# Transformer block: modulated norm, three attention branches, gated mixing, output projection, feed-forward

A Trainium2 kernel in Tile, and a series of changes to it. Each change is traced through the code, then its result is given.

The kernel keeps 256 tokens on chip and streams weights from HBM in `NB`-column blocks; each weight is split into a high and a low float32r part, and `mm3` sums three products in PSUM. `first_chunks` normalises the first chunks of x and starts the input projection under `in_order`, which chains the PE, Activation and DVE instructions of its block each in traced order. Most modulation columns are loaded and reduced on DVE by generators in `bg` and `after`, which `tick` advances between products. Most SBUF tiles come from the pool `slot` with one buffer per tag, so a new tile on a tag waits until the readers of the former one are done. PSUM is shared by two four-bank tags, `acc` and `misc`, and Tile derives the semaphores from the recorded reads and writes.

## The inputs

The reference program's inputs, by name, type and shape:

~~~text
x: float32 [1, 256, 2048]
c: float32 [1, 2048]
w_ada: float32 [1, 2048, 12288]
b_ada: float32 [1, 12288]
norm1_gain: float32 [1, 2048]
norm2_gain: float32 [1, 2048]
w_in: float32 [1, 2048, 13840]
sb_q_gain: float32 [1, 128]
sb_k_gain: float32 [1, 128]
dil_q_gain: float32 [1, 128]
dil_k_gain: float32 [1, 128]
w_gla_a: float32 [1, 16, 512]
b_gla_a: float32 [1, 512]
gla_out_gain: float32 [1, 256]
w_br_sb: float32 [1, 768, 2048]
w_br_dil: float32 [1, 256, 2048]
w_br_gla: float32 [1, 1024, 2048]
w_out: float32 [1, 2048, 2048]
w_ffn_in: float32 [1, 2048, 11264]
w_ffn_out: float32 [1, 5632, 2048]
~~~

## The kernel

This version passes the check below. Parts that the changes do not touch are left out, as marked.

~~~python
from contextlib import ExitStack, contextmanager, nullcontext
import numpy as np
import concourse.bass as bass
import concourse.tile as tile
from concourse import mybir
from concourse.masks import make_identity
from concourse._compat import with_exitstack
F32 = mybir.dt.float32
F32R = mybir.dt.float32r
U8 = mybir.dt.uint8
AF = mybir.ActivationFunctionType
ALU = mybir.AluOpType
AX = mybir.AxisListType
P = 128
T = 256
NT = T // P
D = 2048
KC = D // P
DFF = 5632
NB = 512
EPS = 1e-6
COL_A = 7680
COL_G = 7696
BLK_G = COL_A // 512
N_SB = 6
N_DIL = 6
N_GLA = 4
SEG_SHIFT1, SEG_SCALE1, SEG_GATE1, SEG_SHIFT2, SEG_SCALE2, SEG_GATE2 = range(6)
RATE_IN, RATE_MID, RATE_GATES, RATE_PAIRS, RATE_Y, RATE_LAST = 0.7, 0.6, 0.6, (0.25, 0.2, 0.2), 0.55, 0.75
RATES_OP, RATES_FFN = (0.9, 0.7, 0.0), (0.75, 0.9, 0.7, 0.6)
LOOK = 3
DEFER = 4
AHEAD = 4000
WARM = (8, 2, 2, 2, 2, 3)
BADA = 58
RATE_FIRST = 0.7
BLOCKS_X, BLOCKS_Y, BLOCKS_Z = (1, 2, 3, 4), (5, 6, 7, 8), (9, 10, 11, 12, 0)
TWO = 3
VISITS = ((BLOCKS_X, 1, 4, 4, 5), (BLOCKS_Z, 1, 5, 5, 7), (BLOCKS_Y, 3, 7, 7, 9), (BLOCKS_X, 4, 9, 9, 11),
          (BLOCKS_Y, 7, 11, 11, 13), (BLOCKS_Z, 5, 10, 13, 16))
LAST = {b: (k0, KC) for bs, k0 in ((BLOCKS_X, 9), (BLOCKS_Y, 11), (BLOCKS_Z, 10)) for b in bs}
GLA_LEVELS = (1, 2, 4, 8, 16, 32, 64)
NFF = 11
N2_AT = (10, 11)
FAST = range(2, 11)
OUT_UNITS = (4, 5, 6, 3)
OUT_A = tuple((p, 0) for p in range(8)) + tuple(x for i in range(6) for x in ((8 + i, 1), (14 + i, 0))) + ((20, 0), (21, 0))
OUT_B = ((0, 0), (1, 0)) + tuple(x for a, b in zip((8, 9, 10, 11, 12, 13, 6, 7), (2, 3, 4, 5, 14, 15, 16, 17)) for x in ((a, 1), (b, 0)))
PAIRS = ((0, 0), (1, 0), (5, 1), (2, 0), (6, 1), (7, 1), (3, 0), (4, 0))
# ... lines 50 to 52 left out
FOUR = (2, 3, 5, 6, 8)
RANK = 16
ROW_N1, ROW_N2, ROW_SBQ, ROW_SBK, ROW_DILQ, ROW_DILK, ROW_GB, ROW_GG = 16, 32, 48, 49, 50, 51, 52, 56
def shape_constants():
# ... lines 57 to 63 left out
    for window, dil in ((128, 1), (512, 4), (2048, 16)):
        ok = (delta >= 0) & (delta % dil == 0) & (delta <= window)
        dist.append(np.where(ok, delta, 1e30).astype(np.float32))
    dist = np.stack(dist, axis=1)
    masks = []
    for lv in GLA_LEVELS:
        seg = (i[:, None] // (2 * lv)) == (i[None, :] // (2 * lv))
        masks.append(seg & ((i[:, None] // lv) % 2 == 0) & ((i[None, :] // lv) % 2 == 1))
    masks.append(i[:, None] == i[None, :])
    masks = np.stack(masks, axis=1).astype(np.float32)
    return {"k_low": low, "k_bias": bias, "k_dist": dist, "k_lvl": masks}
@with_exitstack
def trunk(ctx: ExitStack, tc: tile.TileContext, I, out):
    nc = tc.nc
    const = ctx.enter_context(tc.tile_pool(name="const", bufs=1))
    slot = ctx.enter_context(tc.tile_pool(name="slot", bufs=1))
    wp = ctx.enter_context(tc.tile_pool(name="wp", bufs=4))
    sp = ctx.enter_context(tc.tile_pool(name="sp", bufs=3))
    away = ctx.enter_context(tc.tile_pool(name="away", bufs=1, space=bass.MemoryType.DRAM))
    psa = ctx.enter_context(tc.tile_pool(name="psa", bufs=4, space=bass.MemoryType.PSUM))
    psm = ctx.enter_context(tc.tile_pool(name="psm", bufs=4, space=bass.MemoryType.PSUM))
    uid = [0]
    def nm(base):
        uid[0] += 1
        return f"{base}_{uid[0]}"
    def S(tag, shape, dtype=F32):
        return slot.tile(shape, dtype, tag=tag, name=nm(tag))
    def small(shape, dtype=F32, bufs=8):
        return sp.tile(shape, dtype, tag="tiny", name=nm("tiny"), bufs=bufs)
    def scr(shape, dtype=F32):
        return sp.tile(shape, dtype, tag="scr", name=nm("scr"))
    def acc_bank(shape=None):
        return psa.tile(shape or [P, NB], F32, tag="acc", name=nm("acc"))
    def misc_bank(shape):
        return psm.tile(shape, F32, tag="misc", name=nm("misc"))
    @contextmanager
    def prio(offset=AHEAD):
        with tc.high_priority(offset=offset):
            start = tc.cur_priority
            yield
            n = tc.cur_priority - start
        tc.cur_priority += n
# ... lines 106 to 109 left out
    def tick(n):
        state["due"] = state.get("due", 0.0) + n
        while state["due"] >= 1.0:
            state["due"] -= 1.0
            for work in (bg, after):
                if work and next(work[0], "end") == "end":
                    work.pop(0)
    def flush():
        while bg or after:
            tick(1)
    def raw_tile(more):
        i = state["raws"] = (state.get("raws", -1) + 1) % (4 + len(more))
        return S(more[i], [P, 2, NB]) if i < len(more) else wp.tile([P, 2, NB], F32, tag="raw", name=nm("raw"))
    def load_weights(src, k0, k1, b, spare=(), ahead=True, late=None):
        parts = []
        step, w = 2, NB
        with prio() if ahead else nullcontext():
            for ka in range(k0, k1, step):
# ... lines 128 to 134 left out
                else:
                    hi = wp.tile([P, step, w], F32R, tag="whi", name=nm("whi"), bufs=4)
                    lo = wp.tile([P, step, w], F32R, tag="wlo", name=nm("wlo"), bufs=4)
# ... lines 138 to 146 left out
    def mm3(ps, lh, ll, rh, rl, start, stop, seeded=False):
        nc.tensor.matmul(ps, lh, rh, start=start, stop=False, skip_group_check=seeded)
        nc.tensor.matmul(ps, lh, rl, start=False, stop=False, skip_group_check=seeded)
        state["mm"] = nc.tensor.matmul(ps, ll, rh, start=False, stop=stop, skip_group_check=seeded)
# ... lines 151 to 169 left out
    def sums_of(sf, h, a, b):
        (a0, b0), (a1, b1) = ((x[:, a, :], x[:, b, :]) for x in h)
        for dst, x, y, op in (
            (0, a1, b1, ALU.add), (2, a0, a1, ALU.subtract), (1, sf[:, 0], a0, ALU.subtract), (3, b0, sf[:, 1], ALU.subtract)
        ):
            nc.vector.tensor_tensor(sf[:, dst], x, y, op=op)
    def room(tags):
        if len(tags) == 1:
            hl = S(tags[0], [P, 2, 2, NB], F32R)
            return hl[:, 0], hl[:, 1]
        return (S(tag, [P, 2, NB], F32R) for tag in tags)
    def load_pair(src, p, b0, b1, fast, tags):
        def raw_at(b):
            raw = raw_tile(state.get("more_raws", ()))
            nc.sync.dma_start(raw, src[b, :, 2 * p : 2 * p + 2, :])
            return raw
        def sub(dst, x, y):
            chain = state.get("chain")
            with tc.issue_after(chain.ins) if chain is not None else nullcontext():
                done = nc.vector.tensor_tensor(dst, x, y, op=ALU.subtract)
            if "chain" in state:
                state["chain"] = done
            return done
        def split(src):
# ... lines 194 to 198 left out
            else:
                hi = wp.tile([P, 2, NB], F32R, tag="whi", name=nm("whi"), bufs=4)
                lo = wp.tile([P, 2, NB], F32R, tag="wlo", name=nm("wlo"), bufs=4)
# ... lines 202 to 218 left out
    def fast_products(src, b0, b1, order, at, sums, own, other, tags, hooks={}, more=False, look=None):
        ws, splits = [], []
        def load(n):
            while len(ws) < min(n, len(order)):
                ws.append(load_pair(src, order[len(ws)][0], b0, b1, order[len(ws)][1], tags))
                splits.append(state["split"])
# ... lines 225 to 231 left out
        add = lambda dst, x: nc.vector.tensor_tensor(dst, dst, x, op=ALU.add)
        def merge(half):
            with prio(soon):
                add(o[0][half], (first, third)[half])
                add(o[1][half], u[:, 1 - half])
# ... lines 237 to 275 left out
        for half in range(2):
            if end <= last_fast + 2 + half:
                merge(half)
        return o
    def split_from_psum(hi, lo, ps):
        nc.scalar.copy(hi, ps)
        nc.vector.tensor_tensor(lo, ps, hi.bitcast(F32), op=ALU.subtract)
    ident = const.tile([P, P], F32, name="ident")
    make_identity(nc, ident)
    made = next(i for i in reversed(nc.cur_bb.bb.instructions) if i.engine == mybir.EngineType.Pool)
    eps_c = const.tile([P, 3], F32, name="eps_c")
    nc.vector.memset(eps_c[:, 2:3], 1.0)
    ones_r = const.tile([P, P], F32R, name="ones_r")
# ... lines 289 to 293 left out
    vec = const.tile([P, BADA + 6 * KC], F32, name="vec")
    pick = const.tile([P, KC], F32R, name="pick")
    nc.vector.tensor_tensor(pick, ident[:, :KC], ident[:, KC : 2 * KC], op=ALU.add)
    def spread(v, quarters, tag, first=False):
        t = S(tag, [P, 2, P], F32R)
        hl, vT = t[:, 0, :], t[:, 1, :]
        nc.vector.memset(hl.bitcast(F32), 0.0)
        nc.vector.tensor_copy(hl[:, :KC], v)
        nc.vector.tensor_tensor(hl[:, KC : 2 * KC], v, hl[:, :KC].bitcast(F32), op=ALU.subtract)
        for _ in range(4 if tag == "T6" else 1):
            yield
        def behind():
            return nullcontext() if first else tc.issue_after(state["mm"].ins)
        ps = misc_bank([P, P])
        with behind():
            nc.tensor.transpose(ps, hl.bitcast(F32), ident)
        (nc.vector.tensor_copy if first else nc.scalar.copy)(vT, ps)
        yield
        for q, dst in enumerate(quarters):
            ps = misc_bank([P, NB])
            for j in range(4):
                k = 4 * q + j
                with behind():
                    state["spread"] = nc.tensor.matmul(
                        ps[:, j * P : (j + 1) * P], pick[:, k : k + 1].to_broadcast([P, P]), vT, start=True, stop=True
                    )
            if not first:
                nc.scalar.copy(dst, ps)
                yield
            else:
                state.setdefault("spreads", []).append((dst, ps))
    def rsqrt_parts(ss, inv_n, shape):
        v = small(shape)
# ... lines 327 to 334 left out
    def rsqrt(ss, inv_n, shape):
        v = small(shape)
        nc.vector.tensor_scalar(v, ss, inv_n, EPS, op0=ALU.mult, op1=ALU.add)
        y = small(shape)
        nc.scalar.activation(y, v, AF.Ln)
        nc.scalar.activation(y, y, AF.Exp, scale=-0.5)
        z = small(shape)
        nc.vector.tensor_mul(z, y, y)
        nc.vector.tensor_mul(z, z, v)
        nc.vector.tensor_scalar(z, z, -0.5, 1.5, op0=ALU.mult, op1=ALU.add)
        nc.vector.tensor_mul(y, y, z)
        return y
    cB = S("ada", [P, D])
    HALF = D // 2
    def columns_of(name):
        return const.tile([P, 2, KC], F32, name=name)
    def load_column(raw, seg, j, half, queue=nc.sync):
        o = (seg * KC + j) * P
        return queue.dma_start(raw, I["ada_t"][o : o + P, half * HALF : (half + 1) * HALF])
    def column_mac(v, seg, j, half, raw):
        o = BADA + seg * KC + j
        part = v[:, 0, j : j + 1]
        return nc.vector.tensor_tensor_reduce(
            out=raw, in0=raw, in1=cB[:, half * HALF : (half + 1) * HALF], scale=1.0,
            scalar=part if half else vec[:, o : o + 1], op0=ALU.mult, op1=ALU.add,
            accum_out=v[:, 1, j : j + 1] if half else part,
        )
    def scaled_gain(v, row, j0, j1):
        dst = v[:, 1, j0:j1]
        nc.vector.scalar_tensor_tensor(dst, dst, 1.0, vec[:, row + j0 : row + j1], op0=ALU.add, op1=ALU.mult)
    ADA_TAGS = ("T4", "T5", "OS0", "OS1", "OS2", "OD")
    FIRST_TAGS = ("OS0", "OS1", "OS2", "OD", "T4", "T5", "A5", "A6")
    queue = {}
    @contextmanager
    def in_order(engines=("PE", "Activation", "DVE")):
        traced = nc.cur_bb.bb.instructions
        n = len(traced)
        yield
        for i in traced[n:]:
            if i.engine.name in engines:
                if i.engine in queue:
                    tc.add_manual_dep(
                        i, queue[i.engine].name,
                        mybir.DependencyInfo(mybir.DependencyClass.NoSync, mybir.DependencyReason.DATA), reason="in_order",
                    )
                queue[i.engine] = i
    mod1 = {SEG_SHIFT1: columns_of("shift1"), SEG_SCALE1: columns_of("scale1")}
    def gains(k):
        return (mod1[seg][:, 1, k : k + 1] for seg in (SEG_SHIFT1, SEG_SCALE1))
    def chunk_macs(k, raws):
        for seg, raw in zip((SEG_SCALE1, SEG_SHIFT1), (raws[:2], raws[2:])):
            for half in range(2):
                column_mac(mod1[seg], seg, k, half, raw[half])
            if seg == SEG_SCALE1:
                scaled_gain(mod1[seg], ROW_N1, k, k + 1)
    def ada_chunks(k0, k1):
        count = 0
        for k in range(k0, k1):
            if k % 4 == 0:
                with tc.issue_after(state["split"].ins if "split" in state else queue[mybir.EngineType.DVE]):
                    normed(state["root"], k, k + 4)
            for seg in (SEG_SCALE1, SEG_SHIFT1):
                for half in range(2):
                    with prio():
                        raw = S(ADA_TAGS[count % len(ADA_TAGS)], [P, HALF])
                        load_column(raw, seg, k, half)
                        with tc.issue_after(queue[mybir.EngineType.DVE]):
                            column_mac(mod1[seg], seg, k, half, raw)
                    count += 1
                    if half and seg == SEG_SCALE1:
                        scaled_gain(mod1[seg], ROW_N1, k, k + 1)
                    if half and seg == SEG_SHIFT1:
                        make_h(k)
                    yield
    ring = {"tags": ("AR0", "AR1"), "n": 0}
    def araw(shape, dtype=F32):
        ring["n"] += 1
        return S(ring["tags"][ring["n"] % len(ring["tags"])], shape, dtype)
    macs = []
    def mac():
        v, seg, j, half, raw, done = macs.pop(0)
        with tc.issue_after(state["split"].ins):
            column_mac(v, seg, j, half, raw)
        if done is not None:
            after.append(done)
    def ada_segment_steps(v, seg, done):
        for j in range(KC):
            for half in range(2):
                while len(macs) >= len(ring["tags"]) - ring.get("spare", len(ring["tags"]) > 3):
                    mac()
                raw = araw([P, HALF])
                with prio():
                    load_column(raw, seg, j, half, nc.gpsimd)
                macs.append((v, seg, j, half, raw, done if (j, half) == (KC - 1, 1) else None))
                yield
    def last_macs():
        while macs:
            mac()
            yield
    xT = [S(f"T{j}", [P, 4, T]) for j in range(4)]
    def silu_of_c():
        c = vec[:, :KC]
        turned = small([P, KC])
        nc.scalar.activation(turned, c, AF.Exp, scale=-1.0)
        nc.vector.tensor_scalar(turned, turned, 1.0, None, op0=ALU.add)
        nc.vector.reciprocal(turned, turned)
        nc.vector.tensor_mul(turned, turned, c)
        return turned
# ... lines 443 to 466 left out
    def normed(r, k0, k1):
        x = xT[k0 // 4][:, k0 % 4 : (k1 - 1) % 4 + 1]
        nc.vector.tensor_tensor(x, x, r.unsqueeze(1).to_broadcast([P, k1 - k0, T]), op=ALU.mult)
    def keep_warm(n):
        ps = acc_bank()
        for _ in range(n):
            nc.tensor.matmul(ps, ones_r, wide, start=True, stop=True)
# ... lines 474 to 476 left out
    def make_h(k, early=False):
        sh, sc = gains(k)
        src = xT[k // 4][:, k % 4, :]
        hf = scr([P, T])
        hi = hT[0][k // 4][:, k % 4, :]
        nc.scalar.activation(hi, src, AF.Identity, bias=sh, scale=sc)
        if early:
            nc.vector.tensor_scalar(hf, src, sc, sh, op0=ALU.mult, op1=ALU.add)
        else:
            nc.scalar.activation(hf, src, AF.Identity, bias=sh, scale=sc)
        nc.vector.tensor_tensor(hT[1][k // 4][:, k % 4, :], hf, hi.bitcast(F32), op=ALU.subtract)
    def h_at(k, t):
        c = slice(t * P, (t + 1) * P)
        return hT[0][k // 4][:, k % 4, c], hT[1][k // 4][:, k % 4, c]
    w_in = I["w_in"]
    A = [None] * 13
    carried = []
    def proj_block(k0, k1, b, w=None, carry=False, steps=None, bank=acc_bank):
# ... lines 495 to 497 left out
        if seeded:
            with prio():
                for t in range(NT):
                    nc.scalar.copy(pss[t], A[b][:, t, :])
        block(pss, h_at, w_in, k0, k1, b, w=w, go_on=go_on or seeded, more=carry, seeded=seeded or go_on, steps=steps)
        if carry:
            carried.append(pss)
            return
        evict(b, pss)
    def evict(b, pss):
        with prio():
            if A[b] is None:
                A[b] = S(f"A{b}", [P, NT, NB])
            for t in range(NT):
                nc.scalar.copy(A[b][:, t, :], pss[t])
    def first_chunks():
        rows = [S(tag, [P, 4, 2 * P] if i < 4 else [P, HALF]) for i, tag in enumerate(FIRST_TAGS)]
        raws, parts = {}, {}
        def load_mods(k, which):
            for i in which:
                load_column(rows[4 * k + i], (SEG_SCALE1, SEG_SHIFT1)[i // 2], k, i % 2)
        def load_two(k, b, single=False):
            raw = raws[k, b] = wp.tile([P, 2, NB], F32, tag="raw", name=nm("raw"))
            for n in range(2) if single else (slice(0, 2),):
                if single:
                    nc.sync.dma_start(raw[:, n, :], w_in[b + n, :, k, :])
                else:
                    nc.sync.dma_start(raw, w_in[b : b + 2, :, k, :].rearrange("b p c -> p b c"))
        def load_one(k, b):
            raw = raws[k, b] = wp.tile([P, 2, NB], F32, tag="raw", name=nm("raw"))
            nc.sync.dma_start(raw[:, 0, :], w_in[b, :, k, :])
        def cast_one(k, b):
            hi = wp.tile([P, 2, NB], F32R, tag="whi", name=nm("whi"), bufs=4)
            lo = wp.tile([P, 2, NB], F32R, tag="wlo", name=nm("wlo"), bufs=4)
            nc.scalar.copy(hi[:, 0], raws[k, b][:, 0])
            parts[k, b] = hi[:, 0, :], lo[:, 0, :]
            parts[k, b, "lows"] = [
                lambda: nc.vector.tensor_tensor(lo[:, 0], raws[k, b][:, 0], hi[:, 0].bitcast(F32), op=ALU.subtract)
            ]
        def cast_two(k, b, single=False):
            hi = wp.tile([P, 2, NB], F32R, tag="whi", name=nm("whi"), bufs=4)
            lo = wp.tile([P, 2, NB], F32R, tag="wlo", name=nm("wlo"), bufs=4)
            for n in (0, 1) if single else (slice(0, 2),):
                nc.scalar.copy(hi[:, n], raws[k, b][:, n])
            for n in range(2):
                parts[k, b + n] = hi[:, n, :], lo[:, n, :]
            parts[k, b, "lows"] = [
                lambda n=n: nc.vector.tensor_tensor(lo[:, n], raws[k, b][:, n], hi[:, n].bitcast(F32), op=ALU.subtract)
                for n in ((0, 1) if single else (slice(0, 2),))
            ]
        def lows(k, b):
            parts[k, b, "lows"].pop(0)()
        def products(k, b, pss, start, stop):
            wh, wl = parts[k, b]
            for i, l, r in ((0, 0, wh), (1, 1, wh), (2, 0, wl)):
                for t in range(NT):
                    nc.tensor.matmul(pss[t], h_at(k, t)[l], r, start=start and i == 0, stop=stop and i == 2)
        def x_in(j, a, b):
            nc.sync.dma_start(xT[j][:, a:b], I["x_t"][:, 4 * j + a : 4 * j + b, :])
        def mods_in(j, a, b):
            nc.sync.dma_start(rows[j][:, a:b], I["ada_0"][:, 4 * j + a : 4 * j + b, :])
        x_in(0, 0, 4)
        nc.sync.dma_start(vec, I["k_vec"])
        x_in(1, 0, 4)
        x_in(2, 0, 4)
        mods_in(0, 0, 4)
        x_in(3, 0, 2)
        x_in(3, 2, 4)
        mods_in(1, 0, 4)
        mods_in(2, 0, 4)
        mods_in(3, 0, 2)
        mods_in(3, 2, 4)
        load_two(0, 1, True)
        for b in (3, 9, 11):
            load_two(0, b)
        load_mods(1, (0, 1))
        spare = acc_bank()
        def keep_warm(n):
            for _ in range(n):
                nc.tensor.matmul(spare, ones_r, wide, start=True, stop=True)
        with in_order():
            csil = silu_of_c()
            near1 = small([P, 1])
            nc.vector.tensor_scalar(near1, vec[:, BADA + SEG_SCALE1 * KC : BADA + SEG_SCALE1 * KC + 1], 1.0, None, op0=ALU.add)
            keep_warm(WARM[0])
            turned = spread(csil, [cB[:, q * NB : (q + 1) * NB] for q in range(4)], "KC", True)
            next(turned)
            next(turned)
            keep_warm(WARM[1])
# ... lines 587 to 591 left out
            def by_pe(lhs, k, stop=False):
                for i in range(2):
                    c = slice(i * P, (i + 1) * P)
                    nc.tensor.matmul(
                        mods[i], lhs[:, c], eps_c[:, 2:3] if k is None else csil[:, k : k + 1], start=k == 0, stop=stop
                    )
            def on_pe(*ks):
                for k in ks:
                    by_pe(rows[k // 4][:, k % 4, :], k)
            def on_dve(*ks):
                for k in ks:
                    row, c = rows[k // 4][:, k % 4, :], csil[:, k : k + 1]
                    if k == 2:
                        nc.vector.tensor_scalar(part, row, c, None, op0=ALU.mult)
                    else:
                        nc.vector.scalar_tensor_tensor(part, row, c, part, op0=ALU.mult, op1=ALU.add)
# ... lines 608 to 614 left out
            for a in (0, 2):
                squares(3, "AR1", a, a + 2, sums)
            r = state["root"] = root_of(sums, lambda: on_dve(6, 7))
            on_pe(4, 5)
            keep_warm(WARM[4])
# ... lines 620 to 625 left out
            on_pe(14)
            by_pe(rows[3][:, 3, :], 15, True)
            cast_two(0, 1, True)
            lows(0, 1)
# ... lines 630 to 635 left out
            banks = {}
            def start_block(b, k=0):
                if b not in banks:
                    banks[b] = [misc_bank([P, NB]) if b in (3, 4, 11, 12, 6, 7) else acc_bank() for _ in range(NT)]
                products(k, b, banks[b], k == 0, b not in BLOCKS_Y or k == TWO - 1)
            def columns(*which):
                for i in which:
                    seg, half = (SEG_SCALE1, SEG_SHIFT1)[i // 2], i % 2
                    column_mac(mod1[seg], seg, 1, half, rows[4 + i])
                    if i == 1:
                        scaled_gain(mod1[seg], ROW_N1, 1, 2)
            lows(0, 1)
            load_one(0, 0)
            load_mods(1, (2, 3))
            cast_two(0, 3)
            lows(0, 3)
            load_two(0, 5)
            cast_two(0, 9)
            lows(0, 9)
            load_two(0, 7)
            normed(r, 1, 4)
            start_block(1)
            evict(1, banks[1])
            cast_two(0, 11)
            lows(0, 11)
            load_two(1, 5)
            columns(0, 1)
            start_block(2)
            evict(2, banks[2])
            start_block(3)
            evict(3, banks[3])
            cast_one(0, 0)
            lows(0, 0)
            load_two(1, 7)
            rows.extend(S(tag, [P, HALF]) for tag in FIRST_TAGS[:4])
            load_mods(2, range(4))
            columns(2, 3)
            start_block(4)
            evict(4, banks[4])
            start_block(9)
            evict(9, banks[9])
            cast_two(0, 5)
            lows(0, 5)
            load_two(2, 5)
            start_block(10)
            evict(10, banks[10])
            cast_two(0, 7)
            lows(0, 7)
            load_two(2, 7)
            start_block(11)
            evict(11, banks[11])
            make_h(1, True)
            start_block(12)
            evict(12, banks[12])
            cast_two(1, 5)
            lows(1, 5)
            start_block(0)
            evict(0, banks[0])
            cast_two(1, 7)
            lows(1, 7)
            chunk_macs(2, rows[8:12])
            for k in range(TWO):
                if k == 2:
# ... lines 699 to 705 left out
        for b in BLOCKS_Y:
            evict(b, banks[b])
    with prio(30000):
        first_chunks()
    qg_sb = const.tile([P, 2], F32, name="qgains")
# ... lines 711 to 727 left out
    low_r, bias = S("T3", [P, P], F32R), kc[:, 1, :]
    low = S("T5", [P, P])
    nc.sync.dma_start(low, I["k_low"])
    nc.scalar.copy(low_r, low)
    nc.sync.dma_start(bias, I["k_bias"])
    near, far = S("KD", [P, 2, 3 * P]), S("X0", [P, 3 * P])
    nc.sync.dma_start(near, I["k_dist"][:, 0:2, :])
    nc.sync.dma_start(far, I["k_dist"][:, 2, :])
    dist = [near[:, 0, :], near[:, 1, :], far]
    lvl = kc[:, 2:4, :].bitcast(U8).rearrange("p a (b c) -> p (a b) c", c=P)
    lvl_f = S("T4", [P, len(GLA_LEVELS) + 1, P])
    nc.sync.dma_start(lvl_f, I["k_lvl"])
    nc.gpsimd.tensor_copy(lvl, lvl_f)
    wga = kc[: 2 * RANK, 4:8, :].rearrange("p a b -> p (a b)")
    for i in range(2):
        nc.sync.dma_start(wga[i * RANK : (i + 1) * RANK, :], I["w_gla_a"])
    def head(c, t):
        return A[c // 4][:, t, (c % 4) * P : (c % 4 + 1) * P]
    def head2(c):
        return A[c // 4][:, :, (c % 4) * P : (c % 4 + 1) * P]
    def heads(b):
        return A[b].rearrange("p t (h d) -> p t h d", d=P)
# ... lines 750 to 807 left out
        def sums(h):
            lb, w, parts = live[h]
            cum = misc_bank([P, W3])
            for i in range(2):
                nc.tensor.matmul(cum, low_r, parts[:, i, :], start=i == 0, stop=False)
                nc.tensor.matmul(cum[:, P:T], ones_r, parts[:, i, T:W3], start=False, stop=i == 1)
            nc.vector.tensor_tensor(lb, lb, cum, op=ALU.subtract)
            nc.scalar.activation(w, lb, AF.Exp)
        def output(h):
            w, cv = live[h][1], 2 * N_SB + h
            o = misc_bank([P, T])
            nc.tensor.matmul(o, head(cv, 0), w[:, 0:T], start=True, stop=False)
            nc.tensor.matmul(o[:, P:T], head(cv, 1), w[:, T:W3], start=False, stop=True)
            split_from_psum(hi[h // 2][:, h % 2, :], lo[h // 2][:, h % 2, :], o)
        def step(i):
            for work, h in ((output, i - 3), (sums, i - 2), (scores, i)):
                if 0 <= h < N_SB:
                    work(h)
        return hi, lo, step
    def gla():
        hl = S("T6", [P, KC, 2, RANK], F32R)
        raw = wp.tile([P, KC, RANK], F32, tag="raw", name=nm("raw"))
# ... lines 830 to 887 left out
        def at(x, h, t):
            return x[:, h * T + t * P : h * T + (t + 1) * P]
# ... lines 890 to 937 left out
        def vh(h, t):
            return A[11 + h // 2][:, t, (h % 2) * T : (h % 2 + 1) * T]
# ... lines 940 to 954 left out
        norms = const.tile([P, NT * N_GLA], F32, name="gla_norms")
# ... lines 956 to 960 left out
    def dilated():
        prob = [S(f"T{j}", [P, 2, W3]) for j in range(3)]
        mx = const.tile([P, NT, N_DIL], F32, name="dmax")
        sm = const.tile([P, NT, N_DIL], F32, name="dsum")
# ... lines 965 to 982 left out
        def weights():
# ... lines 984 to 986 left out
            G = lambda x, g: x[:, :, 2 * g : 2 * g + 2]
# ... lines 988 to 998 left out
    def mixture_rows(prob, sm, lse, den, spans):
        G = lambda x, g: x[:, :, 2 * g : 2 * g + 2]
        coef = const.tile([P, NT, N_DIL], F32, name="dcoef")
# ... lines 1002 to 1005 left out
        for h in range(N_DIL):
            p = prob[h // 2][:, h % 2, :]
            for t, (a, b) in enumerate(spans):
                state["rows"] = nc.vector.tensor_scalar(p[:, a:b], p[:, a:b], coef[:, t, h : h + 1], None, op0=ALU.mult)
    def mixture(prob):
        oT = S("OD", [P, 2, 2, T], F32R)
        def turn(j):
            out = []
            for g in range(3):
# ... lines 1015 to 1018 left out
                nc.scalar.copy(pT, pt)
                out.append(pT)
            return out
        def products(j, pTs):
            o = misc_bank([P, T])
            for g, pT in enumerate(pTs):
                cv = 30 + 2 * g + j
                nc.tensor.matmul(o, head(cv, 0), pT[:, 0:T], start=g == 0, stop=False)
                nc.tensor.matmul(o[:, P:T], head(cv, 1), pT[:, T:W3], start=False, stop=g == 2)
            split_from_psum(oT[:, 0, j, :], oT[:, 1, j, :], o)
        turned = []
        def first():
            turned.append(turn(0))
        def second():
            products(0, turned[0])
            turned.append(turn(1))
        return oT, {6: first, 9: second, 12: lambda: products(1, turned[1])}
    mod2 = {}
    def columns(seg, v):
        if seg == SEG_SCALE2:
            scaled_gain(v, ROW_N2, 0, KC)
        mod2[seg] = v[:, 1, :]
        yield
    def rows_of(name, v, tags):
        rows = [S(tag, [P, 2 * NB]) for tag in tags]
        quarters = [a[:, c : c + NB] for a in rows for c in (0, NB)]
        yield from spread(v[:, 1, :], quarters, {"gate1": "T6", "gate2": "X0"}[name])
        state[name] = quarters
    def background():
        for seg in (SEG_SHIFT2, SEG_SCALE2, SEG_GATE1, SEG_GATE2):
            v = gate2_v if seg == SEG_GATE2 else columns_of(f"mod_{seg}")
            done = {SEG_GATE1: lambda: rows_of("gate1", v, ("T4", "T5")), SEG_GATE2: lambda: None}.get(seg, lambda: columns(seg, v))
            yield from ada_segment_steps(v, seg, done())
        yield from last_macs()
    gate2_v = columns_of("gate2")
    bg.append(background())
    state["rate"] = RATE_FIRST
    for b in range(0, 3):
        proj_block(*LAST[b], b)
    qk_norm(sb_parts)
    for b in range(3, 5):
        proj_block(*LAST[b], b)
    state["rate"] = RATE_IN
    proj_block(*LAST[5], 5)
    qk_turn(sb_parts[:2], state["mm"].ins)
    sb_hi, sb_lo, sb_step = stick_breaking()
    og, og_norms = gla()
    for b in range(6, 9):
        proj_block(*LAST[b], b)
    qk_norm(dil_parts)
    state["rate"] = RATE_MID
    ring["tags"] = ("AR0", "AR1", "KC", "OD")
    dil_scores, dil_weights = dilated()
    dil_steps = {
        7: lambda: qk_turn(dil_parts[:2], state["mm"].ins),
        10: lambda: qk_turn(dil_parts[2:], state["mm"].ins),
        13: lambda: dil_scores(0, 3),
        15: lambda: dil_scores(3, 6),
    }
    rr = []
    for j in range(2):
        pss = [acc_bank() for _ in range(NT)]
        block(pss, h_at, w_in, 0, KC, 13 + j, steps=dil_steps if j else None)
        r = S(f"A{j}", [P, NT, NB])
        with prio():
            for t in range(NT):
                nc.scalar.copy(r[:, t, :], pss[t])
        rr.append(r)
    gtags = (("A2", "A3", "A4"), ("A7", "A8", "T0"), ("X0", "X1", "X2"), ("A2", "A3", "A4"))
    gates = {}
    def gate_block(n, br, steps=None):
        pss = [acc_bank() for _ in range(NT)]
        block(pss, h_at, w_in, 0, KC, BLK_G + 4 * br + n, steps=steps)
        g = S(gtags[n][br], [P, NT, NB])
        with prio():
            for t in range(NT):
                if n == 0:
# ... lines 1096 to 1099 left out
    def gate_pair(br, order, own, other, rooms, raws=()):
        state["rate"] = RATE_PAIRS[br]
        state["more_rooms"], state["more_raws"] = rooms, raws
        state["tiles"] = len(rooms) - 1
        b = BLK_G + 4 * br + 1
        o = fast_products(w_in, b, b + 1, order, h_at, h_sums, own, other, ("A0", "A1"), look=LOOK)
        with prio():
            for i in range(2):
                g = S(gtags[1 + i][br], [P, NT, NB])
# ... lines 1109 to 1111 left out
    def sums_of_h(p0, n, scratch, tags):
        j, c = p0 // 2, slice(0, 2 * n)
        full = S(scratch[0], [P, 4, T])[:, c]
        with tc.issue_after(state["split"].ins):
            nc.vector.tensor_tensor(full, hT[0][j][:, c].bitcast(F32), hT[1][j][:, c].bitcast(F32), op=ALU.add)
        sf = S(scratch[1], [P, 4, 2, P])[:, :, :n]
# ... lines 1118 to 1172 left out
    def sb_at(k, t):
        c = slice(t * P, (t + 1) * P)
        return sb_hi[k // 2][:, k % 2, c], sb_lo[k // 2][:, k % 2, c]
    def dil_at(k, t):
        c = slice(t * P, (t + 1) * P)
        return od[:, 0, k, c], od[:, 1, k, c]
    def gla_at(k, t):
        c = slice(t * P, (t + 1) * P)
        return ogT[0][k // 4][:, k % 4, c], ogT[1][k // 4][:, k % 4, c]
    ytags = (("A9", "A10"), ("A0", "A1"), ("T1", "T2"), ("A5", "A6"))
    yT = []
    def transpose_split(src, hi, lo, t, bank=misc_bank):
        ps = bank([P, 4, P])
        for i in range(4):
            nc.tensor.transpose(ps[:, i, :], src[:, i * P : (i + 1) * P], ident)
        c = slice(t * P, (t + 1) * P)
        split_from_psum(hi[:, :, c], lo[:, :, c], ps)
# ... lines 1190 to 1206 left out
        def turn():
            for t in range(NT):
                transpose_split(y[:, t, :], hi, lo, t)
# ... lines 1210 to 1214 left out
    gate_pair(1, GATE_PAIRS_3, misc_bank, acc_bank, (("A9", "A10"), ("X1", "T0"), ("T4", "T5")), ("X2", "A8"))
    gate_pair(2, GATE_PAIRS_3, acc_bank, misc_bank, (("A9", "A10"), ("T4", "T5")), ("T0", "X2"))
    ring["tags"] = ("AR0", "AR1", "KC", "KD")
    ring["spare"] = 2
    state["rate"] = RATE_Y
    y_block(0, (misc_bank, acc_bank, acc_bank))
    y_block(1)
    y_block(2)
    X2_TAGS = ("A8", "A2", "A3", "A4")
    x2 = []
    def load_x2(n):
        xr = S(X2_TAGS[n], [P, NT, NB])
        nc.sync.dma_start(xr, I["x_blocks"][n])
        x2.append(xr)
    load_x2(0)
    state["rate"] = RATE_LAST
    for br in range(3):
        gate_block(3, br)
    y_block(3)
    tc.keep_in_program_order(nc.scalar.preload_act_table_set("natural_log_exp_and_others"))
    def y_at(k, t):
        c = slice(t * P, (t + 1) * P)
        return yT[k // 4][0][:, k % 4, c], yT[k // 4][1][:, k % 4, c]
    while "gate1" not in state:
        tick(1)
    gate1 = state["gate1"]
    x2ss = const.tile([P, NT, 4], F32, name="x2ss")
    def residual(n, t, ps):
        xr = x2[n][:, t, :]
        tmp = scr([P, NB])
        nc.vector.tensor_mul(tmp, gate1[n], ps)
        nc.vector.tensor_add(xr, xr, tmp)
        junk = scr([P, NB])
        nc.scalar.activation(junk, xr, AF.Square, accum_out=x2ss[:, t, n : n + 1])
    def norm2_rows(t):
# ... lines 1250 to 1252 left out
        xs = []
        for tag in ("OS0", "T3"):
            xs += [x for x in S(tag, [P, 2, NB]).rearrange("p a c -> a p c")]
        for j in range(KC // 4):
            nc.vector.tensor_scalar(xs[j], x2[j][:, t, :], r, r2, op0=ALU.mult, op1=ALU.mult)
        return xs
    def norm2_turn(t, xs):
        c = slice(t * P, (t + 1) * P)
        banks = []
        for j in range(KC // 4):
            ps = misc_bank([P, 4, P])
            for i in range(4):
                nc.tensor.transpose(ps[:, i, :], xs[j][:, i * P : (i + 1) * P], ident)
            banks.append(ps)
        for j, ps in enumerate(banks):
            hf = S(("OD", "T6")[j - 2], [P, 4, P]) if t == 0 and j >= 2 else scr([P, 4, P])
            h2_raw[j, t] = hf
            for i in range(4):
# ... lines 1271 to 1276 left out
            hi = h2[0][j][:, :, c]
            done = nc.scalar.copy(hi, hf)
            if (j, t) == (0, 0):
                state["late_casts"] = done.ins
            nc.vector.tensor_tensor(h2[1][j][:, :, c], hf, hi.bitcast(F32), op=ALU.subtract)
    h2_raw = {}
    x2_away = []
    def put_away(n):
        x2_away.append(away.tile([P, NT, NB], F32, tag=f"x2_{n}", name=nm("x2")))
        nc.gpsimd.dma_start(x2_away[n], x2[n])
    def bring_back(n, tag):
        x2[n] = S(tag, [P, NT, NB])
        nc.sync.dma_start(x2[n], x2_away[n])
    ring["tags"] = ("A12", "KD", "KC", "H7")
    for n in range(1, 4):
        load_x2(n)
    for n in range(3):
        state["rate"] = RATES_OP[n]
        pss = [acc_bank() for _ in range(NT)]
        block(pss, y_at, I["w_out"], 0, KC, n)
        with prio():
            for t in range(NT):
                residual(n, t, pss[t])
            put_away(n)
    ring.pop("spare")
    while macs:
        mac()
    w = load_weights(I["w_out"], 0, KC, 3, spare=("T0", "AR0", "AR1", "OS1", "OS2", "OD", "A7", "A11"))
    ring["tags"] = ("A12", "KD", "KC")
    while SEG_SCALE2 not in mod2:
        tick(1)
    sh2, sc2 = mod2[SEG_SHIFT2], mod2[SEG_SCALE2]
    h2 = ([S(f"H{j}", [P, 4, T], F32R) for j in range(4)], [S(f"H{4 + j}", [P, 4, T], F32R) for j in range(4)])
    for t in range(NT):
        ps = acc_bank()
        block({t: ps}, y_at, None, 0, KC, 0, w=w, tiles=(t,), steps={N2_AT[0]: lambda: norm2_turn(0, xs)} if t else None,
              pace=0)
        with prio(2 * AHEAD):
            residual(3, t, ps)
            xs = norm2_rows(t)
    put_away(3)
    def h2_at(k, t):
        c = slice(t * P, (t + 1) * P)
        return h2[0][k // 4][:, k % 4, c], h2[1][k // 4][:, k % 4, c]
    ftags = ["A0", "A1", "A5", "A6", "A7", "A9", "A10", "A11", "A12", "T0", "T1", "T2", "T3", "T4", "T5", "OS0",
             "ada", "ada", "AR1", "A4", "H0", "H1"]
    w_ff = I["w_ffn_in"]
    def sums_of_h2():
        out = {}
        for g, tags in ((3, ("OS1", "OS2")), (2, ("AR0", "X0"))):
            sf = S("AR1", [P, 4, 2, P])
            sums_of(sf, [h2_raw[g, t] for t in range(NT)], slice(0, 4, 2), slice(1, 4, 2))
# ... lines 1329 to 1334 left out
    MORE_ROOMS = ((("X1", "X2"), NFF), (("A2", "A3"), NFF), (("A4", "A8"), 10), (("T4", "T5"), 7))
    MORE_RAWS = (("AR1", 10), ("ada", 9))
    def rooms_until(i, rooms):
        return tuple(tags for tags, end in rooms if i < end)
    def fast_unit(i):
        own, other = (acc_bank, misc_bank) if i % 2 else (misc_bank, acc_bank)
        return fast_products(w_ff, i, NFF + i, PAIRS_4 if i in FOUR else PAIRS, h2_at, h2s, own, other, ("OD", "KD"))
    ring["tags"] = ("A12", "KD", "KC", "T0", "A7", "A11")
    act = []
    state["raws"], state["tiles"] = 1, 0
    for i in range(NFF):
# ... lines 1346 to 1355 left out
        elif i == 0:
            w = load_weights(w_ff, 0, KC, 0, spare=("A9", "A10", "A0", "A1", "T1", "T2", "T4", "T5"), late=state["late_casts"])
            state["loads_after"] = state["load"].ins
            for t in range(NT):
                block(pg, h2_at, None, 0, KC, 0, w=w, tiles=(t,), steps=None if t else {N2_AT[1]: lambda: norm2_turn(1, xs)}, pace=0.5)
        else:
            block(pg, h2_at, w_ff, 0, KC, i)
# ... lines 1363 to 1383 left out
        def turn(sgs=sgs, hi=hi, lo=lo, bank=acc_bank if i % 2 else misc_bank):
            for t in range(NT):
                transpose_split(sgs[t], hi, lo, t, bank)
        later.append(turn)
        act.append((hi, lo))
    def act_at(k, t):
        c = slice(t * P, (t + 1) * P)
        return act[k // 4][0][:, k % 4, c], act[k // 4][1][:, k % 4, c]
    LASTK, LASTC = 4, NB // 2
    def add_out(n, t, ps, a=0, end=NB, base=0, store=True):
        tmp = scr([P, end - a])
        nc.vector.tensor_mul(tmp, gate2[n][:, a:end], ps[:, a - base : end - base])
        xr = x2[n][:, t, a:end]
        nc.vector.tensor_add(xr, xr, tmp)
        if store:
            nc.sync.dma_start(out[t * P : (t + 1) * P, n * NB + a : n * NB + end], xr)
    OUT_TAGS = ("AR0", "A8")
    KF = 4 * NFF
    CUT = 2 * len(OUT_B)
# ... lines 1403 to 1421 left out
    def gate2_steps(n):
        for _ in range(n):
            next(gate2_rows, None)
# ... lines 1425 to 1441 left out
    REST = CUT
# ... lines 1443 to 1462 left out
_INS = ["x", "c", "w_ada", "b_ada", "norm1_gain", "norm2_gain", "w_in", "sb_q_gain", "sb_k_gain", "dil_q_gain",
        "dil_k_gain", "w_gla_a", "b_gla_a", "gla_out_gain", "w_br_sb", "w_br_dil", "w_br_gla", "w_out", "w_ffn_in",
        "w_ffn_out"]
_VECTORS = ("c", "norm1_gain", "norm2_gain", "sb_q_gain", "sb_k_gain", "dil_q_gain", "dil_k_gain", "b_gla_a",
            "gla_out_gain", "b_ada")
_WEIGHTS = ("w_in", "w_br_sb", "w_br_dil", "w_br_gla", "w_out", "w_ffn_in", "w_ffn_out")
def blocks_of(w):
    k, c = w.shape
    return np.ascontiguousarray(w.reshape(k // P, P, c // NB, NB).transpose(2, 1, 0, 3))
def kernel(**inputs):
# ... lines 1473 to 1494 left out
    for name, a in arrays.items():
        aps[name] = nc.dram_tensor(name, a.shape, mybir.dt.from_np(a.dtype), kind="ExternalInput").ap()
    out = nc.dram_tensor("out", (T, D), F32, kind="ExternalOutput").ap()
# ... lines 1498 to 1502 left out
~~~

## The check

Each version is built for the chip and then run in the instruction-level simulator with its race detector on. The run must end, and the outputs must be finite and agree with the reference within bounds. A version can fail by a data race (a PSUM bank conflict among them), a semaphore race, a deadlock, NaN or inf, wrong values, a read of memory that it has not written, or a refusal by the build. The simulator fills memory that was never written with NaN and refuses most reads of bytes that still belong to an earlier tile. Tile gives a tile its slot at its first write; tiles of one tag take their slots in the order in which the code first writes them, while other ready work may be reordered; a deadlock over slots is found when the kernel is built.

## Change 1, to the kernel above

~~~diff
--- before.py
+++ after.py
@@ -363,7 +363,7 @@
         dst = v[:, 1, j0:j1]
         nc.vector.scalar_tensor_tensor(dst, dst, 1.0, vec[:, row + j0 : row + j1], op0=ALU.add, op1=ALU.mult)
     ADA_TAGS = ("T4", "T5", "OS0", "OS1", "OS2", "OD")
-    FIRST_TAGS = ("OS0", "OS1", "OS2", "OD", "T4", "T5", "A5", "A6")
+    FIRST_TAGS = ("OS0", "OS1", "OS2", "OD", "T4", "T5", "A9", "A10", "A11", "A12", "A8", "A7")
     queue = {}
     @contextmanager
     def in_order(engines=("PE", "Activation", "DVE")):
@@ -391,7 +391,7 @@
         count = 0
         for k in range(k0, k1):
             if k % 4 == 0:
-                with tc.issue_after(state["split"].ins if "split" in state else queue[mybir.EngineType.DVE]):
+                with tc.issue_after(queue[mybir.EngineType.DVE]):
                     normed(state["root"], k, k + 4)
             for seg in (SEG_SCALE1, SEG_SHIFT1):
                 for half in range(2):
~~~

The change gives `FIRST_TAGS` twelve tags in place of eight, so chunk 2 loads into `A11`, `A12`, `A8` and `A7`, and anchors `normed` on `queue[mybir.EngineType.DVE]`. Two things are to be checked: whether the `rows.extend` tiles of `FIRST_TAGS[:4]` can stay unwritten, and whether `evict(11)` and `evict(12)` can get their slots in the `in_order` sequence that places `chunk_macs(2, rows[8:12])` after them.

`rows` now has twelve tiles, so `load_mods(2, range(4))`, which writes `rows[4 * k + i]`, fills indices 8 to 11: `A11`, `A12`, `A8`, `A7`. The four tiles that `rows.extend` adds stand at 12 to 15, outside both that load and `rows[8:12]`. A tile gets its slot at its first write, so these four hold nothing.

`evict(11)` makes a second tile on `A11` and writes it with `nc.scalar.copy`. The tag has one buffer, and `rows[8]` holds it until `chunk_macs(2, rows[8:12])` has read it. `in_order` chains that DVE work behind `make_h(1, True)`, whose DVE subtract reads `hi` from `nc.scalar.activation`. That activation is chained on Activation behind the copies of `evict(11)`.

So the copy waits for the slot, the slot for `chunk_macs`, `chunk_macs` for the subtract, the subtract for the activation, and the activation for the copy. `evict(12)` has the same fault with `rows[9]` on `A12`, but stands behind on Activation. The build deadlocks on `A11`.

Verdict: it deadlocks.

Result: the version deadlocked.

~~~text
DeadlockException: Deadlock detected!
Tile AR1_455_2068 (needed by I-2069, InstDMACopy from kernel.py::353) is waiting for a slot of tag 'AR1' of pool 'slot' (bufs=1); all of that tag's slots are held by AR1_439_1997.
Tile AR0_456_2083 (needed by I-2084, InstDMACopy from kernel.py::353) is waiting for a slot of tag 'AR0' of pool 'slot' (bufs=1); all of that tag's slots are held by AR0_440_2011.
Tile A11_95_403 (needed by I-404, InstTensorCopy from kernel.py::512) is waiting for a slot of tag 'A11' of pool 'slot' (bufs=1); all of that tag's slots are held by A11_23_115.
Tile misc_109_453 (needed by I-455, InstMatmult from kernel.py::554) is waiting for a slot of tag 'misc' of pool 'psm' (bufs=4); all of that tag's slots are held by misc_93_395, misc_94_396, misc_97_410, misc_98_411.
[cut]
~~~

## Change 2, to the kernel above

~~~diff
--- before.py
+++ after.py
@@ -26,7 +26,7 @@
 N_DIL = 6
 N_GLA = 4
 SEG_SHIFT1, SEG_SCALE1, SEG_GATE1, SEG_SHIFT2, SEG_SCALE2, SEG_GATE2 = range(6)
-RATE_IN, RATE_MID, RATE_GATES, RATE_PAIRS, RATE_Y, RATE_LAST = 0.7, 0.6, 0.6, (0.25, 0.2, 0.2), 0.55, 0.75
+RATE_IN, RATE_MID, RATE_GATES, RATE_PAIRS, RATE_Y, RATE_LAST = 0.8, 0.6, 0.65, (0.42, 0.25, 0.25), 0.55, 0.75
 RATES_OP, RATES_FFN = (0.9, 0.7, 0.0), (0.75, 0.9, 0.7, 0.6)
 LOOK = 3
 DEFER = 4
@@ -348,9 +348,9 @@
     HALF = D // 2
     def columns_of(name):
         return const.tile([P, 2, KC], F32, name=name)
-    def load_column(raw, seg, j, half, queue=nc.sync):
+    def load_column(raw, seg, j, half):
         o = (seg * KC + j) * P
-        return queue.dma_start(raw, I["ada_t"][o : o + P, half * HALF : (half + 1) * HALF])
+        return nc.sync.dma_start(raw, I["ada_t"][o : o + P, half * HALF : (half + 1) * HALF])
     def column_mac(v, seg, j, half, raw):
         o = BADA + seg * KC + j
         part = v[:, 0, j : j + 1]
@@ -363,7 +363,7 @@
         dst = v[:, 1, j0:j1]
         nc.vector.scalar_tensor_tensor(dst, dst, 1.0, vec[:, row + j0 : row + j1], op0=ALU.add, op1=ALU.mult)
     ADA_TAGS = ("T4", "T5", "OS0", "OS1", "OS2", "OD")
-    FIRST_TAGS = ("OS0", "OS1", "OS2", "OD", "T4", "T5", "A5", "A6")
+    FIRST_TAGS = ("OS0", "OS1", "OS2", "OD", "T4", "T5", "A9", "A10", "A11", "A12", "A8", "A7")
     queue = {}
     @contextmanager
     def in_order(engines=("PE", "Activation", "DVE")):
@@ -391,7 +391,7 @@
         count = 0
         for k in range(k0, k1):
             if k % 4 == 0:
-                with tc.issue_after(state["split"].ins if "split" in state else queue[mybir.EngineType.DVE]):
+                with tc.issue_after(queue[mybir.EngineType.DVE]):
                     normed(state["root"], k, k + 4)
             for seg in (SEG_SCALE1, SEG_SHIFT1):
                 for half in range(2):
@@ -423,8 +423,8 @@
                 while len(macs) >= len(ring["tags"]) - ring.get("spare", len(ring["tags"]) > 3):
                     mac()
                 raw = araw([P, HALF])
-                with prio():
-                    load_column(raw, seg, j, half, nc.gpsimd)
+                with prio(), tc.issue_after(state["loads_after"]) if "loads_after" in state else nullcontext():
+                    load_column(raw, seg, j, half)
                 macs.append((v, seg, j, half, raw, done if (j, half) == (KC - 1, 1) else None))
                 yield
     def last_macs():
@@ -571,6 +571,14 @@
         for b in (3, 9, 11):
             load_two(0, b)
         load_mods(1, (0, 1))
+        load_one(0, 0)
+        load_mods(1, (2, 3))
+        for k in range(2):
+            for b in (5, 7):
+                load_two(k, b)
+        load_mods(2, range(4))
+        for b in (5, 7):
+            load_two(2, b)
         spare = acc_bank()
         def keep_warm(n):
             for _ in range(n):
@@ -645,20 +653,15 @@
                     if i == 1:
                         scaled_gain(mod1[seg], ROW_N1, 1, 2)
             lows(0, 1)
-            load_one(0, 0)
-            load_mods(1, (2, 3))
             cast_two(0, 3)
             lows(0, 3)
-            load_two(0, 5)
             cast_two(0, 9)
             lows(0, 9)
-            load_two(0, 7)
             normed(r, 1, 4)
             start_block(1)
             evict(1, banks[1])
             cast_two(0, 11)
             lows(0, 11)
-            load_two(1, 5)
             columns(0, 1)
             start_block(2)
             evict(2, banks[2])
@@ -666,9 +669,6 @@
             evict(3, banks[3])
             cast_one(0, 0)
             lows(0, 0)
-            load_two(1, 7)
-            rows.extend(S(tag, [P, HALF]) for tag in FIRST_TAGS[:4])
-            load_mods(2, range(4))
             columns(2, 3)
             start_block(4)
             evict(4, banks[4])
@@ -676,12 +676,10 @@
             evict(9, banks[9])
             cast_two(0, 5)
             lows(0, 5)
-            load_two(2, 5)
             start_block(10)
             evict(10, banks[10])
             cast_two(0, 7)
             lows(0, 7)
-            load_two(2, 7)
             start_block(11)
             evict(11, banks[11])
             make_h(1, True)
@@ -1045,12 +1043,11 @@
         yield from spread(v[:, 1, :], quarters, {"gate1": "T6", "gate2": "X0"}[name])
         state[name] = quarters
     def background():
-        for seg in (SEG_SHIFT2, SEG_SCALE2, SEG_GATE1, SEG_GATE2):
-            v = gate2_v if seg == SEG_GATE2 else columns_of(f"mod_{seg}")
-            done = {SEG_GATE1: lambda: rows_of("gate1", v, ("T4", "T5")), SEG_GATE2: lambda: None}.get(seg, lambda: columns(seg, v))
-            yield from ada_segment_steps(v, seg, done())
+        for seg in (SEG_SHIFT2, SEG_GATE1, SEG_SCALE2):
+            v = columns_of(f"mod_{seg}")
+            done = rows_of("gate1", v, ("T4", "T5")) if seg == SEG_GATE1 else columns(seg, v)
+            yield from ada_segment_steps(v, seg, done)
         yield from last_macs()
-    gate2_v = columns_of("gate2")
     bg.append(background())
     state["rate"] = RATE_FIRST
     for b in range(0, 3):
@@ -1287,7 +1284,12 @@
     def bring_back(n, tag):
         x2[n] = S(tag, [P, NT, NB])
         nc.sync.dma_start(x2[n], x2_away[n])
+    gate2_v = columns_of("gate2")
+    def gate2_bg():
+        yield from ada_segment_steps(gate2_v, SEG_GATE2, None)
+        yield from last_macs()
     ring["tags"] = ("A12", "KD", "KC", "H7")
+    bg.append(gate2_bg())
     for n in range(1, 4):
         load_x2(n)
     for n in range(3):
~~~

The change raises rates, widens `FIRST_TAGS`, hoists `first_chunks` loads, re-anchors `normed`, moves background loads to `nc.sync`, and puts `SEG_GATE1` before `SEG_SCALE2` and `SEG_GATE2` in `gate2_bg`. Two things are to be checked: whether `rows[8:12]` are read before `evict(11)` and `evict(12)` need `A11` and `A12`, and whether gate1's `T4` and `T5` are written after `gate_pair` is done with them.

With twelve `FIRST_TAGS`, the hoisted `load_mods(2, range(4))` writes `rows[8]` to `rows[11]` on `A11`, `A12`, `A8` and `A7`. Their only printed reads are the macs of `chunk_macs(2, rows[8:12])`, whose line still follows `evict(11)` and `evict(12)`. Loading sooner does not move that read.

The copy of `evict(11)` needs the single `A11` slot, which `rows[8]` keeps until `chunk_macs` has run. On DVE, `in_order` places `chunk_macs` behind the subtract of `make_h(1, True)`. The subtract reads `hi`, and on Activation the instruction that writes `hi` is chained behind the copy of `evict(11)`. The copy, the slot, the macs, the subtract and `hi` wait in a circle. `A12` with `rows[9]` comes second, since the copies of `evict(12)` stand behind.

`rows_of("gate1", ...)` and `gate_pair` come later in the trace. `ada_chunks` anchors `normed` and its macs on `queue[mybir.EngineType.DVE]`, which stands no earlier than the blocked `chunk_macs`, so the build deadlocks at `A11` before gate1's `T4` and `T5` matter.

Verdict: it deadlocks.

Result: the version deadlocked.

~~~text
DeadlockException: Deadlock detected!
Tile A11_91_399 (needed by I-400, InstTensorCopy from kernel.py::512) is waiting for a slot of tag 'A11' of pool 'slot' (bufs=1); all of that tag's slots are held by A11_23_115.
Tile misc_105_449 (needed by I-451, InstMatmult from kernel.py::554) is waiting for a slot of tag 'misc' of pool 'psm' (bufs=4); all of that tag's slots are held by misc_89_391, misc_90_392, misc_93_406, misc_94_407.
Tile raw_136_609 (needed by I-610, InstDMACopy from kernel.py::130) is waiting for a slot of tag 'raw' of pool 'wp' (bufs=4); all of that tag's slots are held by raw_34_149, raw_35_151, raw_36_157, raw_37_159.
Tile T4_151_681 (needed by I-682, InstDMACopy from kernel.py::353) is waiting for a slot of tag 'T4' of pool 'slot' (bufs=1); all of that tag's slots are held by T4_120_548.
[cut]
~~~

## Change 3, to the kernel above

~~~diff
--- before.py
+++ after.py
@@ -348,9 +348,9 @@
     HALF = D // 2
     def columns_of(name):
         return const.tile([P, 2, KC], F32, name=name)
-    def load_column(raw, seg, j, half, queue=nc.sync):
+    def load_column(raw, seg, j, half):
         o = (seg * KC + j) * P
-        return queue.dma_start(raw, I["ada_t"][o : o + P, half * HALF : (half + 1) * HALF])
+        return nc.sync.dma_start(raw, I["ada_t"][o : o + P, half * HALF : (half + 1) * HALF])
     def column_mac(v, seg, j, half, raw):
         o = BADA + seg * KC + j
         part = v[:, 0, j : j + 1]
@@ -423,8 +423,8 @@
                 while len(macs) >= len(ring["tags"]) - ring.get("spare", len(ring["tags"]) > 3):
                     mac()
                 raw = araw([P, HALF])
-                with prio():
-                    load_column(raw, seg, j, half, nc.gpsimd)
+                with prio(), tc.issue_after(state["loads_after"]) if "loads_after" in state else nullcontext():
+                    load_column(raw, seg, j, half)
                 macs.append((v, seg, j, half, raw, done if (j, half) == (KC - 1, 1) else None))
                 yield
     def last_macs():
~~~

The change drops the `queue` parameter of `load_column`, issues the background column loads on `nc.sync`, and places them behind `state["loads_after"]` once it is set. Two things are to be checked: whether a `load_column` waiting for a `ring` slot holds back no weight load that the freeing `column_mac` depends on, and whether the `loads_after` edge closes no cycle with `prio()`.

A ring load takes its slot from the free pool, and the slot returns when the last use of the former tile, for a ring tile its `column_mac`, has finished. That mac is placed behind `state["split"].ins`, which itself follows the weight loads it reads. The Trainium skill's page "DMA: Bandwidth & Descriptors" puts a DMA's semaphore wait on the issuing sequencer, so a placed `load_column` can hold up loads behind it on `nc.sync`. Every weight load its freeing mac rests on is already ahead of it. Until the slot is free the load is not placed, and other ready loads pass it.

`state["loads_after"]` is set in the `elif i == 0` branch to `state["load"].ins`, after `load_weights` has traced that load. The condition covers only the second manager, so the key is read only once it exists. Each edge runs from a later `load_column` back to this earlier load, and a waiting `load_column` holds no slot, because its tile is not yet written. `prio()` raises priority and adds no edge. The edges therefore all point backwards in the trace and close no cycle.

Verdict: it passes the check.

Result: the version passed the check.

## Change 4, to the kernel above

~~~diff
--- before.py
+++ after.py
@@ -391,7 +391,7 @@
         count = 0
         for k in range(k0, k1):
             if k % 4 == 0:
-                with tc.issue_after(state["split"].ins if "split" in state else queue[mybir.EngineType.DVE]):
+                with tc.issue_after(queue[mybir.EngineType.DVE]):
                     normed(state["root"], k, k + 4)
             for seg in (SEG_SCALE1, SEG_SHIFT1):
                 for half in range(2):
~~~

The change makes `ada_chunks` anchor each `normed` call on `queue[mybir.EngineType.DVE]` always, where it had used `state["split"]` once that existed. Two things are to be checked: whether `queue` holds a DVE instruction whenever `ada_chunks` reaches a multiple of four, and whether the in-place write of `xT` stays after the reads for `state["root"]` and before `make_h` without the later anchor.

On leaving its block, `in_order` stores `queue[i.engine] = i`. The block in `first_chunks` holds DVE work such as `normed(r, 1, 4)` and `chunk_macs(2, rows[8:12])`, and the same block sets `state["root"]`, which `normed` needs. The loop in `ada_chunks` already uses the identical lookup around each of its four `column_mac` calls per `k`. The entry is there when `k % 4 == 0` is met.

`normed` multiplies `xT` in place by `r`, and `r` comes from `root_of(sums, ...)`, over sums that the `squares` calls filled from `xT`. Tile records both the read of `r` and the write after read on `xT`, so the write follows those reads. The call covers chunks `k` to `k + 3` and is traced before their `make_h` calls, each of which closes the fourth step of its chunk and reads `xT`; that is a recorded read after write.

`tc.issue_after` adds only an issue edge on DVE. The new edge leads to an instruction already traced, and `normed` creates no tile, so neither a cycle nor a slot claim arises.

Verdict: it passes the check.

Result: the version passed the check.
